# Split-precision F32R operands for the sliding-window attention scores, with the Q/K buffers laid out anew

A Trainium2 kernel in raw Bass, reviewed for correctness before it was run.

## The reference

~~~python
import jax, jax.numpy as jnp
from jax import lax
import numpy as np
D_MODEL = 2048
BATCH = 1
SEQ = 512
DEPTH = 1
HEAD_DIM = 64
N_Q_HEADS = 16
N_KV_HEADS = 4
Q_PER_KV = N_Q_HEADS // N_KV_HEADS
ATTN_WIDTH = N_Q_HEADS * HEAD_DIM
KV_WIDTH = N_KV_HEADS * HEAD_DIM
WINDOW = 128
BLOCK = 128
ROPE_THETA = 500000.0
ROT_DIM = HEAD_DIM // 4
CONV_WIDTH = D_MODEL // 2
CONV_K = 3
N_MEM = 256
X_HEADS = 4
X_HEAD_DIM = 128
X_WIDTH = X_HEADS * X_HEAD_DIM
D_FF = -(-8 * D_MODEL // (3 * 256)) * 256
IN_SIZES = (ATTN_WIDTH, KV_WIDTH, KV_WIDTH, CONV_WIDTH, CONV_WIDTH, CONV_WIDTH, D_MODEL, D_MODEL)
IN_WIDTH = sum(IN_SIZES)
EPS = 1e-6
kernel_name = "hybrid_swa_sink_shortconv_gated_merge"
def rms_norm(x, g):
    xf = x.astype(jnp.float32)
    y = xf * lax.rsqrt(jnp.mean(xf * xf, axis=-1, keepdims=True) + EPS)
    return (y * g.astype(jnp.float32)).astype(x.dtype)
def partial_rope(t, pos):
    half = ROT_DIM // 2
    inv_freq = ROPE_THETA ** (-jnp.arange(0, ROT_DIM, 2, dtype=jnp.float32) / ROT_DIM)
    ang = pos.astype(jnp.float32)[:, None] * inv_freq[None, :]
    cos = jnp.cos(ang)[None, :, None, :]
    sin = jnp.sin(ang)[None, :, None, :]
    tr = t[..., :ROT_DIM].astype(jnp.float32)
    t1, t2 = tr[..., :half], tr[..., half:]
    rot = jnp.concatenate([t1 * cos - t2 * sin, t2 * cos + t1 * sin], axis=-1).astype(t.dtype)
    return jnp.concatenate([rot, t[..., ROT_DIM:]], axis=-1)
def sliding_window_sink_attention(q, k, v, sinks):
    B, S = q.shape[0], q.shape[1]
    nb = S // BLOCK
    qb = q.reshape(B, nb, BLOCK, N_KV_HEADS, Q_PER_KV, HEAD_DIM)
    def with_prev(t):
        tb = t.reshape(B, nb, BLOCK, N_KV_HEADS, HEAD_DIM)
        prev = jnp.pad(tb[:, :-1], ((0, 0), (1, 0), (0, 0), (0, 0), (0, 0)))
        return jnp.concatenate([prev, tb], axis=2)
    kb, vb = with_prev(k), with_prev(v)
    scale = HEAD_DIM ** -0.5
    s = jnp.einsum('bnqkgd,bnckd->bkgnqc', qb, kb).astype(jnp.float32) * scale
    qi = jnp.arange(BLOCK)[:, None]
    c = jnp.arange(2 * BLOCK)[None, :]
    rel = qi + BLOCK - c
    band = (rel >= 0) & (rel < WINDOW)
    not_first = (jnp.arange(nb) > 0)[:, None, None]
    valid = band[None] & (not_first | (c >= BLOCK)[None])
    s = jnp.where(valid, s, -jnp.inf)
    sink = sinks.astype(jnp.float32).reshape(N_KV_HEADS, Q_PER_KV)[None, :, :, None, None, None]
    m = jnp.maximum(jnp.max(s, axis=-1, keepdims=True), sink)
    p = jnp.exp(s - m)
    denom = jnp.sum(p, axis=-1, keepdims=True) + jnp.exp(sink - m)
    w = (p / denom).astype(v.dtype)
    o = jnp.einsum('bkgnqc,bnckd->bnqkgd', w, vb)
    return o.reshape(B, S, ATTN_WIDTH)
def gated_short_conv(u, b_gate, c_gate, conv_w):
    S = u.shape[1]
    v = c_gate * u
    vp = jnp.pad(v, ((0, 0), (CONV_K - 1, 0), (0, 0)))
    y = conv_w[0] * vp[:, 0:S]
    for tap in range(1, CONV_K):
        y = y + conv_w[tap] * vp[:, tap:tap + S]
    return b_gate * y
def memory_cross_attention(h, mem_n, w_xq, w_xkv, w_xo):
    B, S = h.shape[0], h.shape[1]
    q = (h @ w_xq).reshape(B, S, X_HEADS, X_HEAD_DIM)
    kv = mem_n @ w_xkv
    k = kv[..., :X_WIDTH].reshape(B, -1, X_HEADS, X_HEAD_DIM)
    v = kv[..., X_WIDTH:].reshape(B, -1, X_HEADS, X_HEAD_DIM)
    s = jnp.einsum('bshd,bmhd->bhsm', q, k).astype(jnp.float32) * (X_HEAD_DIM ** -0.5)
    p = jax.nn.softmax(s, axis=-1).astype(v.dtype)
    o = jnp.einsum('bhsm,bmhd->bshd', p, v).reshape(B, S, X_WIDTH)
    return o @ w_xo
def swiglu(h, w_gate_up, w_down):
    gu = h @ w_gate_up
    g, u = gu[..., :D_FF], gu[..., D_FF:]
    return (jax.nn.silu(g) * u) @ w_down
def setup_inputs(seed: int = 0) -> dict:
    key = jax.random.key(seed)
    ks = jax.random.split(key, 20)
    f32 = jnp.float32
    def nrm(k, shape, scale):
        return jax.random.normal(k, shape, f32) * scale
    L, D = DEPTH, D_MODEL
    return {
        "x": nrm(ks[0], (BATCH, SEQ, D), 1.0),
        "mem": nrm(ks[1], (BATCH, N_MEM, D), 1.0),
        "g_mix": 1.0 + nrm(ks[2], (L, D), 0.02),
        "w_in": nrm(ks[3], (L, D, IN_WIDTH), D ** -0.5),
        "conv_w": nrm(ks[4], (L, CONV_K, CONV_WIDTH), CONV_K ** -0.5),
        "sinks": nrm(ks[5], (L, N_Q_HEADS), 0.5),
        "w_attn_o": nrm(ks[6], (L, ATTN_WIDTH, D), ATTN_WIDTH ** -0.5),
        "w_conv_o": nrm(ks[7], (L, CONV_WIDTH, D), CONV_WIDTH ** -0.5),
        "w_out": nrm(ks[8], (L, D, D), D ** -0.5),
        "g_xattn": 1.0 + nrm(ks[9], (L, D), 0.02),
        "g_mem": 1.0 + nrm(ks[10], (L, D), 0.02),
        "w_xq": nrm(ks[11], (L, D, X_WIDTH), D ** -0.5),
        "w_xkv": nrm(ks[12], (L, D, 2 * X_WIDTH), D ** -0.5),
        "w_xo": nrm(ks[13], (L, X_WIDTH, D), X_WIDTH ** -0.5),
        "g_ffn": 1.0 + nrm(ks[14], (L, D), 0.02),
        "w_gate_up": nrm(ks[15], (L, D, 2 * D_FF), D ** -0.5),
        "w_down": nrm(ks[16], (L, D_FF, D), D_FF ** -0.5),
        "g_final": 1.0 + nrm(ks[17], (D,), 0.02),
    }
def reference(x, mem, g_mix, w_in, conv_w, sinks, w_attn_o, w_conv_o, w_out,
              g_xattn, g_mem, w_xq, w_xkv, w_xo, g_ffn, w_gate_up, w_down, g_final):
    B, S = x.shape[0], x.shape[1]
    pos = jnp.arange(S, dtype=jnp.int32)
    h = x
    for l in range(DEPTH):
        n = rms_norm(h, g_mix[l])
        z = n @ w_in[l]
        parts = []
        off = 0
        for size in IN_SIZES:
            parts.append(z[..., off:off + size])
            off += size
        q, k, v, cb, cc, ch, ga, gc = parts
        q = partial_rope(q.reshape(B, S, N_Q_HEADS, HEAD_DIM), pos)
        k = partial_rope(k.reshape(B, S, N_KV_HEADS, HEAD_DIM), pos)
        v = v.reshape(B, S, N_KV_HEADS, HEAD_DIM)
        y_attn = sliding_window_sink_attention(q, k, v, sinks[l]) @ w_attn_o[l]
        y_conv = gated_short_conv(ch, cb, cc, conv_w[l]) @ w_conv_o[l]
        merged = jax.nn.sigmoid(ga) * y_attn + jax.nn.sigmoid(gc) * y_conv
        h = h + merged @ w_out[l]
        mem_n = rms_norm(mem, g_mem[l])
        h = h + memory_cross_attention(rms_norm(h, g_xattn[l]), mem_n, w_xq[l], w_xkv[l], w_xo[l])
        h = h + swiglu(rms_norm(h, g_ffn[l]), w_gate_up[l], w_down[l])
    return rms_norm(h, g_final)
_drawn_inputs = setup_inputs
def setup_inputs(seed=0):
    import zlib
    import numpy as np
    out = dict(_drawn_inputs(seed))
    spreads = {}
    factors = {'g_mix': 2.914,
     'sinks': 64.0,
     'g_xattn': 8.0,
     'g_mem': 8.0,
     'g_ffn': 14.119,
     'g_final': 7.987}
    for name, (base, spread) in spreads.items():
        noise = np.random.default_rng([zlib.crc32(name.encode()), seed]).standard_normal(out[name].shape)
        drawn = base * np.exp(spread * noise) if base else spread * noise
        out[name] = __import__('jax').numpy.asarray(drawn.astype(out[name].dtype))
    for name, factor in factors.items():
        out[name] = (out[name] * factor).astype(out[name].dtype)
    return out
~~~

## The kernel before

This version passed the check below.

Parts that the change does not touch are left out, as marked.

~~~python
from contextlib import ExitStack
import numpy as np
import concourse.bass as bass
from concourse import mybir
F32 = mybir.dt.float32
F32R = mybir.dt.float32r
ACT = mybir.ActivationFunctionType
ALU = mybir.AluOpType
P = 128
D = 2048
SEQ = 512
NMEM = 256
KT = D // P
TT = SEQ // P
MT = NMEM // P
HD = 64
NQ = 16
NKV = 4
PAIRS = NQ // 2
ROT = HD // 4
HALF = ROT // 2
THETA = 500000.0
CONV = D // 2
CT = CONV // P
TAPS = 3
XH = 4
XHD = 128
FF = -(-8 * D // (3 * 256)) * 256
FG = FF // 512
EPS = 1e-6
NEG = -3.0e38
# ... lines 32 to 38 left out
B_QKV = 0
B_CONV = B_QKV + 3 * KT
B_MERGE = B_CONV + 6 * KT
MERGE_BLOCKS = 2 * KT + 2 * CT
B_WOUT = B_MERGE + 4 * MERGE_BLOCKS
B_XQ = B_WOUT + 4 * KT
B_XK = B_XQ + KT
B_XV = B_XK + KT
B_XO = B_XV + KT
B_G0 = B_XO + 4 * XH
B_U0 = B_G0 + KT
B_FFN = B_U0 + KT
FFN_BLOCKS = 3 * KT
B_LAST = B_FFN + (FG - 1) * FFN_BLOCKS
G_QKV = 0
G_CONV = 3
G_MERGE = 9
G_WOUT = G_MERGE + 16
G_XQ = G_WOUT + 4
G_XK = G_XQ + 1
G_XV = G_XK + 1
G_XO = G_XV + 1
G_G0 = G_XO + 4
G_U0 = G_G0 + 1
G_FFN = G_U0 + 1
G_LAST = G_FFN + 6 * (FG - 1)
RAW = 4
SPL = 4
XUNITS = XH * TT
UNITS = PAIRS * TT
# ... lines 69 to 74 left out
    return np.concatenate([np.cos(ang), np.sin(ang)], axis=1).astype(np.float32)
def build(nc, x, mem, g_mix, w_in, conv_w, sinks, w_attn_o, w_conv_o, w_out, g_xattn, g_mem,
          w_xq, w_xkv, w_xo, g_ffn, w_gate_up, w_down, g_final, rope, out):
    with ExitStack() as ctx:
        def sem(name):
            return ctx.enter_context(nc.semaphore(name))
        KB = 1024
        base = -(-nc.sbuf_base // 32) * 32
        size = 200 * KB + 7552
        ctx.enter_context(nc.sbuf_tensor("arena", [P, size + base - nc.sbuf_base], mybir.dt.uint8))
        def at(name, off, shape, dt=F32):
            return nc.alloc_sbuf_tensor_at(name, shape, dt, offset=base + off)
        h_hi = at("h_hi", 0, [P, KT, SEQ], F32R)
        h_lo = at("h_lo", 32 * KB, [P, KT, SEQ], F32R)
        raw = at("raw", 64 * KB, [P, RAW, 2, 512])
        w_hi = at("w_hi", 80 * KB, [P, SPL, 512], F32R)
        w_lo = at("w_lo", 88 * KB, [P, SPL, 512], F32R)
        x_sq = at("x_sq", 96 * KB, [P, D])
        q_t = at("q_t", 96 * KB, [P, PAIRS, SEQ])
        k_t = at("k_t", 112 * KB, [P, NKV, SEQ])
        v_d = at("v_d", 120 * KB, [P, TT, NKV, 2, HD])
        acc = at("acc", 96 * KB, [P, KT, SEQ])
        mem_n = at("mem_n", 96 * KB, [P, MT, D])
        mem_sq = at("mem_sq", 112 * KB, [P, D])
        x_nat = at("x_nat", 128 * KB, [P, TT, D])
        conv_t = at("conv_t", 128 * KB, [P, CT, 2, SEQ], F32R)
        stage = at("stage", 160 * KB, [P, TT, 8, HD])
        kdup = at("kdup", 168 * KB, [P, TT, NKV, 2, HD])
        rtmp = at("rtmp", 176 * KB, [P, 4, 8, HALF])
        probs = at("probs", 144 * KB, [P, 3, 2, 256])
        vpad = at("vpad", 150 * KB, [P, 4, 2 + SEQ])
        attn_t = at("attn_t", 160 * KB, [P, PAIRS, 2, SEQ], F32R)
        mrg_t = at("mrg_t", 128 * KB, [P, KT, 2, SEQ], F32R)
        mem_t = at("mem_t", 128 * KB, [P, KT, 2, NMEM], F32R)
        xo_t = at("xo_t", 128 * KB, [P, XH, 2, SEQ], F32R)
        xq_t = at("xq_t", 160 * KB, [P, XH, SEQ])
        kx = at("kx", 168 * KB, [P, XH, NMEM])
        vx = at("vx", 172 * KB, [P, MT, XH * XHD])
        px = at("px", 176 * KB, [P, XUNITS, NMEM])
        act_t = at("act_t", 144 * KB, [P, 4, 2, SEQ], F32R)
        up = at("up", 160 * KB, [P, 4, SEQ])
        gfin = at("gfin", 176 * KB, [P, D])
        y_out = at("y_out", 0, [P, TT, D])
        tile4 = at("tile4", 192 * KB, [P, 4, SEQ])
        pt_x = at("pt_x", 96 * KB, [P, XH, MT, SEQ])
        o = 200 * KB
        rbc = at("rbc", o, [P, SEQ]); o += 2 * KB
        pt_s = at("pt_s", o, [P, 2, 2, P]); ssq = at("ssq", o, [P, SEQ]); o += 2 * KB
        mask = at("mask", o, [P, 256]); o += KB
        ident = at("ident", o, [P, P]); o += 512
# ... lines 125 to 143 left out
        bank = [ctx.enter_context(nc.psum_tensor(f"bank{i}", [P, 512], F32)) for i in range(8)]
        A, B = bank[0:4], bank[4:8]
        def banks(g):
            if g < G_MERGE:
                return B if g >= G_CONV or g == 1 else A
# ... lines 149 to 155 left out
        s_const = sem("constants_ready")
        s_raw = [sem(f"raw_loaded{i}") for i in range(RAW)]
        s_hi = sem("weights_hi_ready")
        s_lo = sem("weights_lo_ready")
        s_used = sem("weights_used")
        s_done = sem("bank_done")
        s_freed = sem("bank_freed")
        s_parT = sem("gains_transposed")
        s_par = sem("gains_ready")
        s_xT = sem("x_transposed")
        s_xhi = sem("x_hi_ready")
        s_xlo = sem("x_lo_ready")
        s_ssx = sem("x_squares_ready")
        s_rcol = sem("x_rstd_ready")
        s_rT = sem("rstd_broadcast")
        s_rbc = sem("rbc_ready")
        s_stage = sem("qkv_stage_ready")
        s_tr = sem("qkv_transposed")
        s_qkv = sem("qkv_ready")
        s_s = sem("scores_done")
        s_sm = sem("masked_scores_ready")
        s_e = sem("exp_done")
        s_p = sem("probs_ready")
        s_pT = sem("probs_transposed")
        s_pts = sem("probs_t_ready")
        s_o = sem("heads_done")
        s_ohi = sem("heads_hi_ready")
        s_olo = sem("heads_lo_ready")
        s_chi = sem("conv_hi_ready")
        s_clo = sem("conv_lo_ready")
        s_gate = sem("gate_ready")
        s_mg = sem("merged_tiles")
        s_mhi = sem("merged_hi_ready")
        s_mlo = sem("merged_lo_ready")
        s_hs = sem("h_sum_ready")
        s_hhi = sem("h_hi_ready")
        s_hlo = sem("h_lo_ready")
# ... lines 193 to 220 left out
        def _(sp):
# ... lines 222 to 228 left out
            def load(n0, per, i, c, w, row, col):
                n = n0 + c
                free = 2 * (n - RAW) + 2
                if i is None:
                    if n >= RAW:
                        sp.wait_ge(s_lo, free)
                    src = w[row:row + 256, col:col + 512].rearrange("(b p) n -> p b n", p=P)
                    sp.dma_start(raw[:, n % RAW, :, :], src).then_inc(s_raw[n % RAW], 16)
                else:
                    need = sp.to_reg(i * (2 * per) + free)
                    src = w[bass.ds(row, 256), bass.ds(col, 512)].rearrange("(b p) n -> p b n", p=P)
                    sp.dma_start(raw[:, n % RAW, :, :], src).wait_op(s_lo, need, "sem-ge").then_inc(s_raw[n % RAW], 16)
            wi, wc, wa, wo = w_in[0], w_conv_o[0], w_attn_o[0], w_out[0]
            for g, col in enumerate((Q0, Q0 + 512, K0)):
# ... lines 243 to 306 left out
        def _(pe):
            def wait_block(b0, per, i, k):
                pe.wait_ge(s_lo, b0 + k + 1 + (i * per if i is not None else 0))
            def columns(bk, k, n, hi, lo, width=SEQ, wait_bank=None):
                s = k % SPL
                for j in range(4):
# ... lines 313 to 319 left out
                    if k == n - 1:
                        mm.then_inc(s_done, 1)
                if k < n - 1:
                    mm.then_inc(s_used, 1)
            def rows(bk, k, n, hi, lo, tiles, inc, wait_bank=None):
                s = k % SPL
                for j in range(tiles):
# ... lines 327 to 332 left out
                    if k == n - 1:
                        mm.then_inc(s_done, inc)
                if k < n - 1:
                    mm.then_inc(s_used, 1)
            def freed(g, per=0, i=None):
                return lambda j: pe.wait_ge(s_freed, 4 * (g - 2) + j + 1 + (i * per if i is not None else 0))
            def square_sums(bk, n):
                pe.wait_ge(s_sqa, n)
                for t in range(TT):
                    mm = pe.matmul(bk[:, t:t + 1], ssq[:, t * P:(t + 1) * P], ones[:, 0:1], start=True, stop=True)
                mm.then_inc(s_sum, 1)
            def broadcast_rstd(bk, n):
                pe.wait_ge(s_rcol, n)
                for t in range(TT):
                    mm = pe.matmul(bk[:, t * P:(t + 1) * P], rcol[:, t:t + 1].to_broadcast([P, P]), ident[:, :],
                                   start=True, stop=True)
                mm.then_inc(s_rT, 1)
            pe.wait_ge(s_const, 3)
            for m in range(TT * 4):
# ... lines 352 to 356 left out
                for q in range(4):
                    k = 4 * kg + q
                    mm = pe.transpose(bank[m % 8][:, q * P:(q + 1) * P], x_nat[:, t, k * P:(k + 1) * P], ident[:, :])
                mm.then_inc(s_xT, 1)
                if m == 3:
                    pe.wait_ge(s_prow, 80)
# ... lines 363 to 365 left out
            def qkv_transposes(g, t):
                pe.wait_ge(s_stage, 4 * g + t + 1)
                src = stage[:, t, :, :].rearrange("p h d -> p (h d)") if g < 2 else kdup[:, t, :, :, :].rearrange("p h a d -> p (h a d)")
                for q in range(4):
                    mm = pe.transpose(banks(g)[t][:, q * P:(q + 1) * P], src[:, q * P:(q + 1) * P], ident[:, :])
                mm.then_inc(s_tr, 1)
            for g in range(3):
                for k in range(KT):
                    wait_block(B_QKV + KT * g, 0, None, k)
                    if g == 0 and k == 0:
                        pe.wait_ge(s_xlo, 16)
                    if g == 1 and k == 0:
                        pe.wait_ge(s_rbc, 1)
                    if g == 2 and k == 0:
                        pe.wait_ge(s_qkv, 4)
                    rows(banks(g), k, KT, h_hi[:, k, :], h_lo[:, k, :], TT, 1)
                    if g == 0 and k == 13:
                        broadcast_rstd(B[0], 1)
                    if g and 6 <= k < 10:
                        qkv_transposes(g - 1, k - 6)
            S0, S1, PT, O = A
            def scores(u):
                p, n = divmod(u, TT)
                c0 = 0 if n else P
                pe.wait_ge(s_qkv, 12)
                if u:
                    pe.wait_ge(s_sm, u)
                for e in range(2):
                    r = slice(HD * e, HD * e + HD)
                    mm = pe.matmul((S0, S1)[e][:, c0:256], q_t[r, p, n * P:(n + 1) * P],
                                   k_t[r, p // 2, (n - 1) * P + c0:(n + 1) * P], start=True, stop=True)
                mm.then_inc(s_s, 1)
            def probs_transposes(u):
                n = u % TT
                pe.wait_ge(s_p, u + 1)
                if u:
                    pe.wait_ge(s_pts, u)
                else:
                    pe.wait_ge(s_qkv, 12)
                for c in range(0 if n else 1, 2):
                    for e in range(2):
                        mm = pe.transpose(PT[:, (2 * c + e) * P:(2 * c + e + 1) * P],
                                          probs[:, u % 3, e, c * P:(c + 1) * P], ident[:, :])
                mm.then_inc(s_pT, 1)
            def heads(u):
                p, n = divmod(u, TT)
                pe.wait_ge(s_pts, u + 1)
                if u:
                    pe.wait_ge(s_olo, u)
                for c in range(0 if n else 1, 2):
                    mm = pe.matmul(O[:, 0:256], v_d[:, n - 1 + c, p // 2, :, :].rearrange("p a d -> p (a d)"),
                                   pt_s[:, c, :, :].rearrange("p e q -> p (e q)"), start=(c == 0 or n == 0), stop=(c == 1))
                mm.then_inc(s_o, 1)
            for g in range(6):
                for k in range(KT):
                    wait_block(B_CONV + KT * g, 0, None, k)
                    if g == 0 and k == 0:
                        pe.wait_ge(s_qkv, 8)
                    def wb(j):
                        if g:
# ... lines 426 to 439 left out
            with pe.Fori(0, 4) as i:
                b, g = B_MERGE, G_MERGE
                for kind in range(4):
                    n = KT if kind % 2 == 0 else CT
                    for k in range(n):
# ... lines 445 to 447 left out
                        else:
# ... lines 449 to 451 left out
                            hi, lo = src[:, k, 0, :], src[:, k, 1, :]
                        columns(banks(g), k, n, hi, lo, wait_bank=freed(g, 16, i))
                    b += n
                    g += 1
# ... lines 456 to 462 left out
            for k in range(KT):
                wait_block(B_XQ, 0, None, k)
                pe.wait_ge(s_hlo, k + 1)
                columns(banks(G_XQ), k, KT, h_hi[:, k, :], h_lo[:, k, :], wait_bank=freed(G_XQ))
                if k == 9:
                    square_sums(B[0], KT)
                if k == 12:
                    broadcast_rstd(B[0], 2)
                if 10 <= k < 14:
                    for m in range(2 * (k - 10), 2 * (k - 10) + 2):
# ... lines 473 to 477 left out
                        for q in range(4):
                            mm = pe.transpose(B[1 + m % 3][:, q * P:(q + 1) * P],
                                              mem_n[:, t, (4 * kg + q) * P:(4 * kg + q + 1) * P], ident[:, :])
                        mm.then_inc(s_mT, 1)
            for k in range(KT):
                wait_block(B_XK, 0, None, k)
# ... lines 484 to 487 left out
            def x_scores(u):
# ... lines 489 to 493 left out
                pe.matmul(B[u % 4][:, 0:NMEM], xq_t[:, h, t * P:(t + 1) * P], kx[:, h, :],
                          start=True, stop=True).then_inc(s_xs, 1)
            def x_transposes(h):
                for c in range(MT):
# ... lines 498 to 501 left out
                    for t in range(TT):
                        pe.wait_ge(s_xp, TT * h + t + 1)
                        mm = pe.transpose(A[2 + c][:, t * P:(t + 1) * P], px[:, TT * h + t, c * P:(c + 1) * P], ident[:, :])
                    mm.then_inc(s_xpT, 1)
            for k in range(KT):
                wait_block(B_XV, 0, None, k)
                rows(banks(G_XV), k, KT, mem_t[:, k, 0, :], mem_t[:, k, 1, :], MT, 2, wait_bank=freed(G_XV))
                for u in x_units(k):
                    x_scores(u)
# ... lines 511 to 513 left out
            for h in range(XH):
# ... lines 515 to 517 left out
                for c in range(MT):
                    mm = pe.matmul(B[h][:, :], vx[:, c, h * XHD:(h + 1) * XHD], pt_x[:, h, c, :],
                                   start=(c == 0), stop=(c == MT - 1))
                mm.then_inc(s_xoo, 1)
            for c in range(4):
                for k in range(XH):
                    wait_block(B_XO + XH * c, 0, None, k)
                    pe.wait_ge(s_xolo, k + 1)
                    def wb(j):
                        if c == 0:
                            pe.wait_ge(s_xolo, j + 1)
                        if c >= 2:
                            pe.wait_ge(s_freed, 4 * (G_XO + c - 2) + j + 1)
                    columns(banks(G_XO + c), k, XH, xo_t[:, k, 0, :], xo_t[:, k, 1, :], wait_bank=wb)
            def hidden(g, b, per_g, per_b, i, norm=False):
                for k in range(KT):
                    wait_block(b, per_b, i, k)
                    if norm:
                        pe.wait_ge(s_hlo, KT + k + 1)
                    columns(banks(g), k, KT, h_hi[:, k, :], h_lo[:, k, :], wait_bank=freed(g, per_g, i))
                    if norm and k == 12:
                        square_sums(A[0], 2 * KT)
                    if norm and k == 14:
                        broadcast_rstd(A[0], 3)
            def down(g, b, alo, per_g, per_b, i):
                for c in range(4):
                    for k in range(4):
                        wait_block(b + 4 * c, per_b, i, k)
                        if c == 0:
                            pe.wait_ge(s_alo, alo + k + 1 + (i * 4 if i is not None else 0))
                        columns(banks(g + c), k, 4, act_t[:, k, 0, :], act_t[:, k, 1, :], wait_bank=freed(g + c, per_g, i))
            hidden(G_G0, B_G0, 0, 0, None, norm=True)
            pe.wait_ge(s_rbc, 3)
# ... lines 551 to 556 left out
            FB = banks(G_LAST)
            square_sums(FB[0], 3 * KT)
            for m in range(TT * 4):
# ... lines 560 to 567 left out
                for q in range(4):
                    mm = pe.transpose(bk[:, q * P:(q + 1) * P], acc[:, 4 * kg + q, t * P:(t + 1) * P], ident[:, :])
                mm.then_inc(s_fT, 1)
        @block.scalar
        def _(act):
            def hi(b0, g, k, gain=None, per=0, gper=0, i=None):
# ... lines 574 to 582 left out
                sc = 1.0 if gain is None else gain[:, k:k + 1]
                nc.scalar.activation(w_hi[:, s, :], raw[:, n % RAW, (b0 + k) % 2, :], ACT.Copy, scale=sc).then_inc(s_hi, 1)
            def group(b0, g, n, gain=None, per=0, gper=0, i=None, after=None):
                for k in range(n):
                    hi(b0, g, k, gain, per, gper, i)
                    if after and n > 4 and 4 <= k < 8:
                        after(k - 4)
                if after and n <= 4:
                    for j in range(4):
                        after(j)
            for m in range(TT * 4):
                t, kg = divmod(m, 4)
                act.wait_ge(s_xT, m + 1)
                nc.scalar.activation(h_hi[:, 4 * kg:4 * kg + 4, t * P:(t + 1) * P],
                                     bank[m % 8][:, :].rearrange("p (k q) -> p k q", k=4), ACT.Copy).then_inc(s_xhi, 1)
                if m == 4:
                    act.wait_ge(s_parT, 1)
                    nc.scalar.activation(par[:, :], bank[7][:, 0:88], ACT.Copy).then_inc(s_par, 1)
                    act.wait_ge(s_par, 1)
            def root(n, dst, var):
                act.wait_ge(s_var, n)
                nc.scalar.activation(dst, var, ACT.Sqrt).then_inc(s_root, 1)
            def q_out(g, t):
                act.wait_ge(s_tr, 4 * g + t + 1)
                dst = q_t[:, 4 * g:4 * g + 4, t * P:(t + 1) * P] if g < 2 else k_t[:, :, t * P:(t + 1) * P]
                nc.scalar.activation(dst, banks(g)[t][:, :].rearrange("p (k q) -> p k q", k=4), ACT.Copy).then_inc(s_qkv, 1)
            for g in range(3):
                for k in range(KT):
                    hi(B_QKV + KT * g, G_QKV + g, k, gmix)
                    if g == 0 and 4 <= k < 8:
                        if k > 4:
                            act.wait_ge(s_ssx, k - 4)
                        nc.scalar.activation(x_sq[:, :], x_nat[:, k - 4, :], ACT.Square,
                                             accum_out=ssx[:, k - 4:k - 3]).then_inc(s_ssx, 1)
                    if g == 0 and k == 10:
                        root(1, rcol[:, :], rtm[:, :])
                    if g and 10 <= k < 14:
                        q_out(g - 1, k - 10)
            def exps(u):
                r, n = u % 3, u % TT
                s, c0 = st_a[:, u % 4], 0 if n else P
                act.wait_ge(s_sm, u + 1)
                for e in range(2):
                    nc.scalar.activation(probs[:, r, e, c0:256], probs[:, r, e, c0:256], ACT.Exp, bias=s[:, 1, e:e + 1],
                                         accum_out=s[:, 2, e:e + 1])
                nc.scalar.activation(s[:, 3, :], s[:, 4, :], ACT.Exp).then_inc(s_e, 1)
            def probs_out(u):
                act.wait_ge(s_pT, u + 1)
                if u:
                    act.wait_ge(s_o, u)
                c0 = 0 if u % TT else 1
                nc.scalar.activation(pt_s[:, c0:2, :, :].rearrange("p c e q -> p (c e q)"),
                                     PT_[:, 256 * c0:512], ACT.Copy).then_inc(s_pts, 1)
            def heads_hi(u):
                p, n = divmod(u, TT)
                act.wait_ge(s_o, u + 1)
                for e in range(2):
                    r = slice(HD * e, HD * e + HD)
                    last = nc.scalar.activation(attn_t[r, p, 0, n * P:(n + 1) * P], O_[r, e * P:(e + 1) * P], ACT.Copy)
                last.then_inc(s_ohi, 1)
            PT_, O_ = A[2], A[3]
            for g in range(6):
                for k in range(KT):
                    hi(B_CONV + KT * g, G_CONV + g, k, gmix)
                    if g == 0 and 10 <= k < 14:
                        q_out(2, k - 10)
                    if g == 3 and 8 <= k < 12:
                        act.wait_ge(s_freed, 4 * (G_CONV + 2) + k - 7)
                        nc.scalar.activation(conv_t[:, k - 8, 0, :], tile4[:, k - 8, :], ACT.Copy).then_inc(s_chi, 1)
                    if k % 2:
                        slot = KT // 2 * g + k // 2
                        if 0 <= slot - 12 < UNITS:
                            heads_hi(slot - 12)
                        if 0 <= slot - 11 < UNITS:
                            probs_out(slot - 11)
                        if 0 <= slot - 8 < UNITS:
                            exps(slot - 8)
            def conv_hi(j):
                act.wait_ge(s_freed, 4 * (G_CONV + 5) + j + 1)
                nc.scalar.activation(conv_t[:, 4 + j, 0, :], tile4[:, j, :], ACT.Copy).then_inc(s_chi, 1)
            def gate(g, func, gper=0, i=None):
                def f(j):
                    act.wait_ge(s_freed, 4 * g + j + 1 + (i * (4 * gper) if i is not None else 0))
                    nc.scalar.activation(tile4[:, j, :], tile4[:, j, :], func).then_inc(s_gate, 1)
                return f
            def merged_hi(k):
# ... lines 669 to 672 left out
                if k >= 8:
                    act.wait_ge(s_mg, k + 1)
                nc.scalar.activation(mrg_t[:, k, 0, :], acc[:, k, :], ACT.Copy).then_inc(s_mhi, 1)
            M, G, MB = B_MERGE, G_MERGE, MERGE_BLOCKS
            group(M, G, KT, gmix, after=conv_hi)
# ... lines 678 to 690 left out
            group(M + 2 * KT + CT, G + 3, CT, after=gate(G + 2, ACT.Sigmoid))
            def h_part(t, src):
                act.wait_ge(s_hs, t + 1)
                nc.scalar.activation(h_hi[:, t % KT, :], src, ACT.Copy).then_inc(s_hhi, 1)
            def square(t, src, dst):
                if t % KT >= 4:
                    act.wait_ge(s_sqa, t - 3)
                nc.scalar.activation(dst, src, ACT.Square).then_inc(s_sqr, 1)
            def wout_after(t):
                j = t % 4
# ... lines 701 to 720 left out
            def mem_hi(m):
                kg, t = divmod(m, MT)
                act.wait_ge(s_mT, m + 1)
                nc.scalar.activation(mem_t[:, 4 * kg:4 * kg + 4, 0, t * P:(t + 1) * P],
                                     B[1 + m % 3][:, :].rearrange("p (k q) -> p k q", k=4), ACT.Copy).then_inc(s_mthi, 1)
            def rbc_out(bk, n):
                act.wait_ge(s_rT, n)
                nc.scalar.activation(rbc[:, :], bk[:, :], ACT.Copy).then_inc(s_rbc, 1)
            for k in range(KT):
                hi(B_XQ, G_XQ, k, gx)
# ... lines 731 to 748 left out
            def probs_after(k):
                for u in x_units(k - 8):
                    if u % TT == TT - 1:
                        h = u // TT
                        for c in range(MT):
                            act.wait_ge(s_xpT, 2 * h + c + 1)
                            nc.scalar.activation(pt_x[:, h, c, :], A[2 + c][:, :], ACT.Copy).then_inc(s_xpt, 1)
            for k in range(KT):
                hi(B_XV, G_XV, k, gm)
# ... lines 758 to 763 left out
            act.wait_ge(s_done, 4 * G_XV + 4)
            nc.scalar.activation(vx[:, 1, :], banks(G_XV)[1][:, :], ACT.Copy).then_inc(s_freed, 2)
            hi(B_XO, G_XO, XH - 1)
            probs_after(KT + XH - 1)
# ... lines 768 to 781 left out
            def hidden_hi(n0, i=None):
                def f(j):
                    act.wait_ge(s_upp, n0 + j + 1 + (i * 4 if i is not None else 0))
                    nc.scalar.activation(act_t[:, j, 0, :], tile4[:, j, :], ACT.Copy).then_inc(s_ahi, 1)
                return f
            for k in range(KT):
# ... lines 788 to 819 left out
        def _(dve):
            step = [0]
            def link(ins):
                ins.then_inc(s_v, 1)
                step[0] += 1
                dve.wait_ge(s_v, step[0])
            def rsqrt(n, dst, var, tmp, total):
                nc.vector.tensor_scalar(var, total, 1.0 / D, EPS, ALU.mult, ALU.add).then_inc(s_var, 1)
                dve.wait_ge(s_root, n)
# ... lines 829 to 832 left out
                return nc.vector.tensor_tensor(dst, dst, tmp, ALU.mult)
            def lo(b0, per, i, k, g=None):
                n = (b0 + k) // 2
                s = (b0 + k) % SPL
                dve.wait_ge(s_hi, b0 + k + 1 + (i * per if i is not None else 0))
                src = raw[:, n % RAW, (b0 + k) % 2, :]
                if g is None:
                    nc.vector.tensor_tensor(w_lo[:, s, :], src, w_hi[:, s, :], ALU.subtract).then_inc(s_lo, 1)
                else:
                    nc.vector.scalar_tensor_tensor(w_lo[:, s, :], src, g[:, k:k + 1], w_hi[:, s, :],
                                                   ALU.mult, ALU.subtract).then_inc(s_lo, 1)
            def group(b0, n, g=None, per=0, i=None, after=None):
                for k in range(n):
                    lo(b0, per, i, k, g)
# ... lines 847 to 855 left out
            for m in range(TT * 4):
# ... lines 857 to 859 left out
                nc.vector.tensor_tensor(h_lo[sl], bank[m % 8][:, :].rearrange("p (k q) -> p k q", k=4), h_hi[sl],
                                        ALU.subtract).then_inc(s_xlo, 1)
            def rotate(v, nh, t):
                t1, t2 = v[:, :, 0:HALF], v[:, :, HALF:ROT]
# ... lines 864 to 871 left out
                return nc.vector.tensor_tensor(t2, r[:, 2, 0:nh, :], r[:, 3, 0:nh, :], ALU.add)
            def qkv_out(g, t):
                done(g, t)
                if g:
# ... lines 876 to 880 left out
                if g < 2:
                    rotate(stage[:, t, :, :], 8, t).then_inc(s_stage, 1)
                else:
                    link(rotate(stage[:, t, 0:NKV, :], NKV, t))
                    for a in range(2):
                        nc.vector.tensor_copy(v_d[:, t, :, a, :], stage[:, t, NKV:2 * NKV, :])
                        last = nc.vector.tensor_copy(kdup[:, t, :, a, :], stage[:, t, 0:NKV, :])
                    last.then_inc(s_stage, 1)
            for k in range(KT):
                lo(B_QKV, 0, None, k, gmix)
                if k == 9:
                    dve.wait_ge(s_ssx, TT)
                    rsqrt(1, rcol[:, :], rtm[:, :], rtp[:, :], ssx[:, :]).then_inc(s_rcol, 1)
                    dve.wait_ge(s_rcol, 1)
                    dve.wait_ge(s_small, 32)
                    link(nc.vector.tensor_scalar(nsnk[:, :], snk[:, :], -1.0, None, ALU.mult))
            dve.wait_ge(s_rT, 1)
            nc.vector.tensor_copy(rbc[:, :], B[0][:, :]).then_inc(s_rbc, 1)
            group(B_QKV + KT, KT, gmix, after=lambda j: qkv_out(0, j))
            group(B_QKV + 2 * KT, KT, gmix, after=lambda j: qkv_out(1, j))
            def masked(u):
                p, n = divmod(u, TT)
                s, c0 = st_a[:, u % 4], 0 if n else P
                dve.wait_ge(s_s, u + 1)
                if u >= 3:
                    dve.wait_ge(s_pT, u - 2)
                for e in range(2):
                    ins = nc.vector.tensor_tensor_reduce(out=probs[:, u % 3, e, c0:256], in0=A[e][:, c0:256], in1=mask[:, c0:256],
                                                         scale=HD ** -0.5, scalar=NEG, op0=ALU.add, op1=ALU.max,
                                                         accum_out=s[:, 0, e:e + 1])
                link(ins)
                link(nc.vector.scalar_tensor_tensor(s[:, 1, :], s[:, 0, :], -1.0, nsnk[:, 2 * p:2 * p + 2], ALU.mult, ALU.min))
                nc.vector.tensor_tensor(s[:, 4, :], s[:, 1, :], snk[:, 2 * p:2 * p + 2], ALU.add).then_inc(s_sm, 1)
            def normalised(u):
                s, c0 = st_a[:, u % 4], 0 if u % TT else P
                dve.wait_ge(s_e, u + 1)
                link(nc.vector.tensor_tensor(s[:, 5, :], s[:, 2, :], s[:, 3, :], ALU.add))
                link(nc.vector.reciprocal(s[:, 5, :], s[:, 5, :]))
# ... lines 919 to 935 left out
            def v_out(g, j):
                done(G_CONV + g, j)
                nc.vector.tensor_tensor(vpad[:, j, 2:2 + SEQ], B[j][:, :], tile4[:, j, :], ALU.mult).then_inc(s_freed, 1)
            def v_more(g, j):
                ct = 4 * (g // 3) + j
# ... lines 941 to 944 left out
                link(nc.vector.scalar_tensor_tensor(tile4[:, j, :], vpad[:, j, 2:2 + SEQ], tap[2], tile4[:, j, :], ALU.mult, ALU.add))
                link(nc.vector.tensor_tensor(tile4[:, j, :], tile4[:, j, :], rbc[:, :], ALU.mult))
            def y_out_(g, j):
                done(G_CONV + g, j)
                nc.vector.tensor_tensor(tile4[:, j, :], B[j][:, :], tile4[:, j, :], ALU.mult).then_inc(s_freed, 1)
            def y_more(g, j):
                ct = 4 * (g // 3) + j
                dve.wait_ge(s_chi, ct + 1)
                nc.vector.tensor_tensor(conv_t[:, ct, 1, :], tile4[:, j, :], conv_t[:, ct, 0, :], ALU.subtract).then_inc(s_clo, 1)
            outs, more = (c_out, v_out, y_out_), (c_more, v_more, y_more)
            def conv_out(g):
                for j in range(4):
                    outs[g % 3](g, j)
            for g in range(6):
                for k in range(KT):
                    lo(B_CONV + KT * g, 0, None, k, gmix)
                    if g == 0 and 3 <= k < 7:
                        qkv_out(2, k - 3)
                    if g == 0 and k == 8:
                        link(nc.vector.memset(vpad[:, :, 0:2], 0.0))
                    if g and (g - 1) % 3 != 2 and k in (4, 6, 8, 10):
                        more[(g - 1) % 3](g - 1, k // 2 - 2)
                    if g == 3 and 11 <= k < 15:
                        y_more(2, k - 11)
                    if k % 2:
                        slot = KT // 2 * g + k // 2
                        if 0 <= slot - 9 < UNITS:
                            normalised(slot - 9)
                        if 0 <= slot - 12 < UNITS:
                            heads_lo(slot - 12)
                        if g and k == 1:
                            conv_out(g - 1)
                        if 0 <= slot - 8 < UNITS:
                            masked(slot - 8)
            def gate_out(g, per=0, i=None):
                def f(j):
                    done(g, j, per, i)
                    if g == G_G0:
                        dve.wait_ge(s_rbc, 3)
                    nc.vector.tensor_tensor(tile4[:, j, :], banks(g)[j][:, :], rbc[:, :], ALU.mult).then_inc(s_freed, 1)
                return f
            def branch_out(g, first, gates, t, per=0, gper=0, i=None):
                def f(j):
# ... lines 988 to 992 left out
                    if not first:
                        out_of(g, j, per, i)
                        nc.vector.tensor_tensor(dst, dst, tile4[:, j, :], ALU.add).then_inc(s_mg, 1)
                return f
            M, G = B_MERGE, G_MERGE
# ... lines 998 to 1011 left out
            def merged_lo(k):
                dve.wait_ge(s_mhi, k + 1)
                nc.vector.tensor_tensor(mrg_t[:, k, 1, :], acc[:, k, :], mrg_t[:, k, 0, :], ALU.subtract).then_inc(s_mlo, 1)
            group(M + KT, CT, None, after=gate_out(G))
            for k in range(KT):
# ... lines 1017 to 1023 left out
            group(M + 2 * KT + CT, CT, None, after=gate_out(G + 2))
            def h_sum(g, t, dst):
                j = t % 4
                done(g, j)
                nc.vector.tensor_tensor(dst, banks(g)[j][:, :], h_hi[:, t % KT, :], ALU.add).then_inc(s_freed, 1)
                dve.wait_ge(s_freed, 4 * g + j + 1)
                nc.vector.tensor_tensor(dst, dst, h_lo[:, t % KT, :], ALU.add).then_inc(s_hs, 1)
            def h_part(t, src):
                dve.wait_ge(s_hhi, t + 1)
                nc.vector.tensor_tensor(h_lo[:, t % KT, :], src, h_hi[:, t % KT, :], ALU.subtract).then_inc(s_hlo, 1)
            def add_square(t, sq):
                dve.wait_ge(s_sqr, t + 1)
# ... lines 1036 to 1068 left out
            def mem_lo(m):
# ... lines 1070 to 1072 left out
                nc.vector.tensor_tensor(mem_t[:, ks, 1, ts], B[1 + m % 3][:, :].rearrange("p (k q) -> p k q", k=4),
                                        mem_t[:, ks, 0, ts], ALU.subtract).then_inc(s_mtlo, 1)
            for k in range(KT):
                lo(B_XQ, 0, None, k, gx)
# ... lines 1077 to 1189 left out
            FB = banks(G_LAST)
# ... lines 1191 to 1199 left out
_INS = ["x", "mem", "g_mix", "w_in", "conv_w", "sinks", "w_attn_o", "w_conv_o", "w_out", "g_xattn", "g_mem",
        "w_xq", "w_xkv", "w_xo", "g_ffn", "w_gate_up", "w_down", "g_final"]
def kernel(**inputs):
# ... lines 1203 to 1206 left out
    for name in _INS:
        a = np.ascontiguousarray(inputs[name])
        arrays[f"in_{name}_dram"] = a
        args.append(nc.dram_tensor(f"in_{name}_dram", a.shape, mybir.dt.from_np(a.dtype), kind="ExternalInput").ap())
    arrays["rope_dram"] = rope_table()
    args.append(nc.dram_tensor("rope_dram", (SEQ, 2 * HALF), F32, kind="ExternalInput").ap())
    args.append(nc.dram_tensor("out_0_dram", (1, SEQ, D), F32, kind="ExternalOutput").ap())
# ... lines 1214 to 1217 left out
~~~

## The change

The change replaces the full fp32 score matmuls by F32R matmuls on high and low parts of q and k, as the projections already do. For each head, q_hi sits on its own 64 partitions and q_lo on the other 64. One 128-row matmul against the duplicated k_hi then gives q_hi·k_hi + q_lo·k_hi, and a 64-row matmul adds q_hi·k_lo. ScalarE writes the high parts and VectorE the low parts. The staging buffers move into the dead x_nat space so that q_s can share its bytes with attn_t.

~~~diff
--- before.py
+++ after.py
@@ -89,21 +89,22 @@
         raw = at("raw", 64 * KB, [P, RAW, 2, 512])
         w_hi = at("w_hi", 80 * KB, [P, SPL, 512], F32R)
         w_lo = at("w_lo", 88 * KB, [P, SPL, 512], F32R)
         x_sq = at("x_sq", 96 * KB, [P, D])
-        q_t = at("q_t", 96 * KB, [P, PAIRS, SEQ])
-        k_t = at("k_t", 112 * KB, [P, NKV, SEQ])
-        v_d = at("v_d", 120 * KB, [P, TT, NKV, 2, HD])
+        k_hi = at("k_hi", 96 * KB, [P, NKV, SEQ], F32R)
+        k_lo = at("k_lo", 104 * KB, [P, NKV, SEQ], F32R)
+        v_d = at("v_d", 112 * KB, [P, TT, NKV, 2, HD])
         acc = at("acc", 96 * KB, [P, KT, SEQ])
         mem_n = at("mem_n", 96 * KB, [P, MT, D])
         mem_sq = at("mem_sq", 112 * KB, [P, D])
         x_nat = at("x_nat", 128 * KB, [P, TT, D])
         conv_t = at("conv_t", 128 * KB, [P, CT, 2, SEQ], F32R)
-        stage = at("stage", 160 * KB, [P, TT, 8, HD])
-        kdup = at("kdup", 168 * KB, [P, TT, NKV, 2, HD])
-        rtmp = at("rtmp", 176 * KB, [P, 4, 8, HALF])
+        stage = at("stage", 128 * KB, [P, TT, 8, HD])
+        kdup = at("kdup", 136 * KB, [P, TT, NKV, 2, HD])
+        rtmp = at("rtmp", 152 * KB, [P, 4, 8, HALF])
         probs = at("probs", 144 * KB, [P, 3, 2, 256])
         vpad = at("vpad", 150 * KB, [P, 4, 2 + SEQ])
+        q_s = at("q_s", 160 * KB, [P, PAIRS, 2, SEQ], F32R)
         attn_t = at("attn_t", 160 * KB, [P, PAIRS, 2, SEQ], F32R)
         mrg_t = at("mrg_t", 128 * KB, [P, KT, 2, SEQ], F32R)
         mem_t = at("mem_t", 128 * KB, [P, KT, 2, NMEM], F32R)
         xo_t = at("xo_t", 128 * KB, [P, XH, 2, SEQ], F32R)
@@ -170,8 +171,9 @@
         s_rT = sem("rstd_broadcast")
         s_rbc = sem("rbc_ready")
         s_stage = sem("qkv_stage_ready")
         s_tr = sem("qkv_transposed")
+        s_qhi = sem("qk_hi_ready")
         s_qkv = sem("qkv_ready")
         s_s = sem("scores_done")
         s_sm = sem("masked_scores_ready")
         s_e = sem("exp_done")
@@ -391,10 +393,11 @@
                 if u:
                     pe.wait_ge(s_sm, u)
                 for e in range(2):
                     r = slice(HD * e, HD * e + HD)
-                    mm = pe.matmul((S0, S1)[e][:, c0:256], q_t[r, p, n * P:(n + 1) * P],
-                                   k_t[r, p // 2, (n - 1) * P + c0:(n + 1) * P], start=True, stop=True)
+                    q, ks = slice(n * P, (n + 1) * P), slice((n - 1) * P + c0, (n + 1) * P)
+                    pe.matmul((S0, S1)[e][:, c0:256], q_s[:, p, e, q], k_hi[:, p // 2, ks], start=True, stop=False)
+                    mm = pe.matmul((S0, S1)[e][:, c0:256], q_s[r, p, e, q], k_lo[r, p // 2, ks], start=False, stop=True)
                 mm.then_inc(s_s, 1)
             def probs_transposes(u):
                 n = u % TT
                 pe.wait_ge(s_p, u + 1)
@@ -601,12 +604,18 @@
                     act.wait_ge(s_par, 1)
             def root(n, dst, var):
                 act.wait_ge(s_var, n)
                 nc.scalar.activation(dst, var, ACT.Sqrt).then_inc(s_root, 1)
-            def q_out(g, t):
+            def qk_hi(g, t):
                 act.wait_ge(s_tr, 4 * g + t + 1)
-                dst = q_t[:, 4 * g:4 * g + 4, t * P:(t + 1) * P] if g < 2 else k_t[:, :, t * P:(t + 1) * P]
-                nc.scalar.activation(dst, banks(g)[t][:, :].rearrange("p (k q) -> p k q", k=4), ACT.Copy).then_inc(s_qkv, 1)
+                src, ts = banks(g)[t][:, :].rearrange("p (k q) -> p k q", k=4), slice(t * P, (t + 1) * P)
+                if g < 2:
+                    for e in range(2):
+                        r = slice(HD * e, HD * e + HD)
+                        last = nc.scalar.activation(q_s[r, 4 * g:4 * g + 4, e, ts], src[r], ACT.Copy)
+                else:
+                    last = nc.scalar.activation(k_hi[:, :, ts], src, ACT.Copy)
+                last.then_inc(s_qhi, 1)
             for g in range(3):
                 for k in range(KT):
                     hi(B_QKV + KT * g, G_QKV + g, k, gmix)
                     if g == 0 and 4 <= k < 8:
@@ -616,9 +625,9 @@
                                              accum_out=ssx[:, k - 4:k - 3]).then_inc(s_ssx, 1)
                     if g == 0 and k == 10:
                         root(1, rcol[:, :], rtm[:, :])
                     if g and 10 <= k < 14:
-                        q_out(g - 1, k - 10)
+                        qk_hi(g - 1, k - 10)
             def exps(u):
                 r, n = u % 3, u % TT
                 s, c0 = st_a[:, u % 4], 0 if n else P
                 act.wait_ge(s_sm, u + 1)
@@ -644,9 +653,9 @@
             for g in range(6):
                 for k in range(KT):
                     hi(B_CONV + KT * g, G_CONV + g, k, gmix)
                     if g == 0 and 10 <= k < 14:
-                        q_out(2, k - 10)
+                        qk_hi(2, k - 10)
                     if g == 3 and 8 <= k < 12:
                         act.wait_ge(s_freed, 4 * (G_CONV + 2) + k - 7)
                         nc.scalar.activation(conv_t[:, k - 8, 0, :], tile4[:, k - 8, :], ACT.Copy).then_inc(s_chi, 1)
                     if k % 2:
@@ -895,10 +904,26 @@
                     dve.wait_ge(s_small, 32)
                     link(nc.vector.tensor_scalar(nsnk[:, :], snk[:, :], -1.0, None, ALU.mult))
             dve.wait_ge(s_rT, 1)
             nc.vector.tensor_copy(rbc[:, :], B[0][:, :]).then_inc(s_rbc, 1)
-            group(B_QKV + KT, KT, gmix, after=lambda j: qkv_out(0, j))
-            group(B_QKV + 2 * KT, KT, gmix, after=lambda j: qkv_out(1, j))
+            def qk_lo(g, t):
+                dve.wait_ge(s_qhi, 4 * g + t + 1)
+                src, ts = banks(g)[t][:, :].rearrange("p (k q) -> p k q", k=4), slice(t * P, (t + 1) * P)
+                if g < 2:
+                    for e in range(2):
+                        r, other = slice(HD * e, HD * e + HD), slice(HD * (1 - e), HD * (1 - e) + HD)
+                        last = nc.vector.tensor_tensor(q_s[other, 4 * g:4 * g + 4, e, ts], src[r],
+                                                       q_s[r, 4 * g:4 * g + 4, e, ts], ALU.subtract)
+                else:
+                    last = nc.vector.tensor_tensor(k_lo[:, :, ts], src, k_hi[:, :, ts], ALU.subtract)
+                last.then_inc(s_qkv, 1)
+            for g in (1, 2):
+                for k in range(KT):
+                    lo(B_QKV + KT * g, 0, None, k, gmix)
+                    if 3 <= k < 7:
+                        qkv_out(g - 1, k - 3)
+                    if 11 <= k < 15:
+                        qk_lo(g - 1, k - 11)
             def masked(u):
                 p, n = divmod(u, TT)
                 s, c0 = st_a[:, u % 4], 0 if n else P
                 dve.wait_ge(s_s, u + 1)
@@ -959,8 +984,10 @@
                 for k in range(KT):
                     lo(B_CONV + KT * g, 0, None, k, gmix)
                     if g == 0 and 3 <= k < 7:
                         qkv_out(2, k - 3)
+                    if g == 0 and 11 <= k < 15:
+                        qk_lo(2, k - 11)
                     if g == 0 and k == 8:
                         link(nc.vector.memset(vpad[:, :, 0:2], 0.0))
                     if g and (g - 1) % 3 != 2 and k in (4, 6, 8, 10):
                         more[(g - 1) % 3](g - 1, k // 2 - 2)
~~~

## The check

The check is the build for the chip, then a run in the instruction-level simulator with its race detector on. The run must end, and the outputs must be finite and agree with the reference within bounds. The ways it can end:

A. it passes
B. a data race: two accesses to the same memory (SBUF, PSUM or DRAM) that nothing orders, a PSUM bank conflict among them
C. a semaphore race: a wait that different increments can meet, or an increment or clear that is not ordered with a wait and can change what the wait sees
D. deadlock or hang: instructions wait on each other for ever, whether the build finds the cycle, the simulator stops, or the run times out
E. NaN or inf turns up in an output or on the way
F. wrong values: finite, but they differ from the reference by more than the check allows
G. a read of memory that was never written or still holds another tile's data, or an access out of bounds
H. the build refuses the kernel: no space, an operand or instruction that the hardware rules do not allow, or a check of the builder such as low-precision accumulation
I. the chip stops the program with an error

## The review, before the run

**Score algebra.** `kdup` puts the same key head on both partition halves, so `k_hi` and `k_lo` are duplicated. ScalarE writes `q_s[r, ..., e, ts]` and VectorE writes `q_s[other, ..., e, ts]`, which fills all 128 partitions for both e. `q_s[:, p, e, q]` against `k_hi` gives (q_hi + q_lo)·k_hi. `q_s[r, p, e, q]` against `k_lo[r, ...]` adds q_hi·k_lo. Both matmuls cover `c0:256`, with start=True and then start=False. Only q_lo·k_lo is dropped, a product of two residuals, and the projections already rely on this kind of split. For n = 0, `ks` is 0..128; otherwise it is 256 wide. The key head is p // 2. All are correct.

**q_s over attn_t (160–192 KB).** Both are [P, 8, 2, 512] of 4 bytes. Unit (p, n) reads `q_s[:, p, 0:2, n*P:(n+1)*P]`, and `heads_hi`/`heads_lo` overwrite exactly that slot. ScalarE writes after `act.wait_ge(s_o, u + 1)`, and VectorE has passed `s_s` for u. No other unit's query is touched.

**stage, kdup, rtmp over x_nat (128–160 KB).** Stage is 128–136, kdup 136–144, rtmp 152–153. The last x_nat readers are the PE transposes and the ScalarE squares. VectorE passes `dve.wait_ge(s_ssx, TT)` at k = 9 of the first group, and the transposes are behind its earlier `s_xhi` waits, before the first `qkv_out`.

**Later users of that space.** conv_t tiles 0–3 (128–144 KB) are written in convolution group 3, long after ScalarE waited for `s_tr` 12. vpad (150–158 KB) covers rtmp. Its memset at k = 8 follows `link(rotate(...))` of the last staging tile at k = 6. probs (144–150 KB) touches neither.

**k_hi, k_lo, v_d (96–120 KB).** Only k_hi meets x_sq. ScalarE is ordered behind its last square through `s_ssx`, VectorE and `s_var`. acc comes after attention, as before.

**PSUM.** ScalarE reads bank t and increments `s_qhi`. VectorE reads the same bank after `dve.wait_ge(s_qhi, 4 * g + t + 1)`, so the two reads never share a bank at once. The PE reuses A after `s_qkv` 4, B after 8, and A for scores after 12. Since `s_qkv` now comes from `qk_lo`, each wait covers both readers.

**Counts.** `s_qhi` and `s_qkv` each get one increment per (g, t), 12 in all, each from a single engine. The increment sits on the second instruction of an in-order pair, as in `heads_hi`.

**Deadlock.** For g = 1, PE transposes run at k = 6–9, ScalarE copies at 10–13, VectorE subtractions at 11–14. VectorE's block 14 needs only PE block 10 consumed, and the PE does not wait for `s_qkv` until the next group. The last set must finish by VectorE k = 14 of convolution group 0. `masked(0)` is at slot 8, so scores of unit 0 should fall around slot 7 or 8, at k = 15 or later. A PE wait would lock only if placed before block 10 was consumed. The PE slot table is not shown, but an offset that early is unlikely.

**Build rules.** `qk_lo` has one PSUM and one SBUF input on the same start partition and an output on the other half (0 ↔ 64). The Trainium skill's "VectorE: DVE Perf Modes" restricts start quadrants between two SBUF inputs, not between input and output. Producers write F32R outputs, and M is 128. The 64-row F32R matmul keeps the row slices of the old fp32 one. It follows a 128-row matmul in the same bank, but their rows overlap, so they are not disjoint row tiles. q_s ends at 192 KB, where tile4 begins.

**Least trust.** The partition-shifted subtraction in `qk_lo`, with the 64-row F32R matmul accumulating onto a 128-row one. No line or rule shown forbids either.

A 0.81, B 0.05, C 0.01, D 0.03, E 0.01, F 0.03, G 0.01, H 0.04, I 0.01

Forecast: A

## The result

The version passed the check.

## Which parts matter

Each of these was run through the same check:

- the change without its part at lines 899 to 963 (from `group(B_QKV + KT, KT, gmix, after=lambda j: qkv_out(0, j))`) of the kernel before: deadlocked ("DeadlockException: Deadlock detected! / simulate(): machine quiescent with 43 timeline(s) still parked — deadlock: /   core 0 I-1423: parked on DeviceAcquire { device: Engine { engine: PE, component: WAIT_STAGE }, role: OTHER, parts: DeviceParts { mask: 65535, mode: 0 } }")

## Why

The version passed, so the simulator and its race detector found nothing against the orderings below. The one run with a part left out bears on the VectorE half alone.

**What the ablation shows.** Without the change at lines 899 to 963, the new `qk_lo` and its calls are gone, and the run deadlocks. In the changed code ScalarE's `qk_hi` ends with `last.then_inc(s_qhi, 1)`, so `qk_lo`'s `last.then_inc(s_qkv, 1)` is the only printed increment of `s_qkv`. The first PE wait on it in code order is `pe.wait_ge(s_qkv, 4)`, at k = 0 of the third projection group. With no producer, that wait cannot be met. The tool message names a parked PE instruction and no semaphore, so this reading comes from the code.

**PSUM banks with two readers.** Each transposed bank is now read by ScalarE and then by VectorE. `dve.wait_ge(s_qhi, 4 * g + t + 1)` puts the second read after the first. The Trainium skill's page "PSUM — Partial Sum Buffer" counts two engines reading one bank and quadrant at once as a collision. The PE reuses the banks after `s_qkv` 4, 8 and 12, which VectorE raises after both reads. Had `s_qkv` stayed on the ScalarE copy, the PE could have written a bank that VectorE was still reading (not run).

**Counts.** There are three groups of four tiles, with one increment per tile, on that tile's last instruction. `s_qhi` and `s_qkv` both reach 12, the value of `s_qkv` that `scores` waits for.

**Progress.** In projection groups 1 and 2, VectorE stages at k = 3–6, the PE transposes at 6–9, ScalarE copies at 10–13 and VectorE subtracts at 11–14. With `SPL` = 4, VectorE's block 14 needs the PE only through block 10. The PE waits for those subtractions at the start of the next group. For the last set, in convolution group 0, the PE's transposes and its calls of `scores` are among the lines left out, so the evidence there is the passing run.

**q_s on top of attn_t.** Both are [P, 8, 2, 512] at 160 KB. Unit (p, n) reads the two 128-column slots that its own `heads_hi` and `heads_lo` (whose lines are left out) later replace. `act.wait_ge(s_o, u + 1)` follows `heads(u)`, which needs the probabilities made from the scores of u. A different index order in one of the two would have let one unit overwrite another's queries (not run).

**Staging buffers.** `stage` had to leave 160 KB. The first set of `q_s` fills pairs 0–3, 160–176 KB, and the next `qkv_out` would have written `stage` over 160–168 KB (not run). Its new place is dead `x_nat` space. ScalarE waits for all `s_xT` before its squares, and VectorE passes `dve.wait_ge(s_ssx, TT)` before staging. `rtmp` lies under `vpad`; the memset at k = 8 follows the linked rotations at k = 3–6.

**Numbers.** For head e, `q_s[r, ..., e]` holds the high part and `q_s[other, ..., e]` the low part. Because `kdup` repeats the key head on both halves, the 128-row matmul gives (q_hi + q_lo)·k_hi. The 64-row one adds q_hi·k_lo. Of the four partial products, q_lo·k_lo is the one left out. Writing the low part to `r` would have destroyed the high part (not run).

**Not settled.** The ablation proves that the VectorE part is needed. It does not test the bank order, the aliasing or the margin in precision. No error figure is shown.

## On a chip

The pass leaves open whether a chip keeps the same precision with F32R operands, and whether the 64-row matmul may follow the 128-row one into the same bank. The Trainium skill's page "PSUM — Partial Sum Buffer" reports collisions between different row tiles of one tiling mode and does not report this mixture; for F32R precision nothing shown decides.

## The review in hindsight

The forecast was right. The step that decided it is "Since `s_qkv` now comes from `qk_lo`, each wait covers both readers", together with the count of 12 increments from a single engine. The ablation fits it: with `qk_lo` gone, no printed line raises `s_qkv`, and the run deadlocks.

The progress argument, "VectorE's block 14 needs only PE block 10 consumed", was worked out from the slot count; the wait that frees a weight slot is among the lines left out. The review also said openly that the PE slot table was not printed.

One step in the staging paragraph rests on lines left out. It says that the transposes of `x_nat` are "behind its earlier `s_xhi` waits", but no printed line shows such a wait on VectorE. A printed chain does the work: ScalarE's `act.wait_ge(s_xT, m + 1)` for every m, then its squares, then `dve.wait_ge(s_ssx, TT)`.

The place trusted least, the partition-shifted subtraction and the 64-row accumulation, passed.

## What to carry to other kernels

When a buffer gets a second reader on another engine, move the "free" semaphore to the last reader and chain the two readers; then check that the old semaphore still has a producer for every wait. The run without the VectorE part deadlocked, and in the printed code that part holds the only producer. In PSUM the chain matters even between two reads, because the Trainium skill counts two engines reading one bank and quadrant at once as a collision.
